# A change to a kernel

A Trainium2 kernel in raw Bass. Each change is traced through the code before it is run; then its result is given, and at the end why.

## The inputs

From the reference program:

~~~python
D_MODEL = 1024
BATCH = 1
SEQ = 256
DEPTH = 1
GRID_W = 64
WIN_H = 8
WIN_W = 16
NA_HEADS = 8
NA_HEAD_DIM = 64
NA_WIDTH = NA_HEADS * NA_HEAD_DIM
SG_GROUPS = 4
SG_GROUP_DIM = 128
SG_WIDTH = SG_GROUPS * SG_GROUP_DIM
SG_CHUNK = 128
IN_COLS = 3 * NA_WIDTH + 2 * SG_WIDTH + 2 * D_MODEL
PEER_HEADS = 8
PEER_N_KEYS = 128
PEER_N_EXPERTS = PEER_N_KEYS * PEER_N_KEYS
PEER_KEY_DIM = 256
PEER_HALF = PEER_KEY_DIM // 2
PEER_TOPK = 16
PEER_BLOCK = 128
DN_ALPHA = (2 * DEPTH) ** 0.25
DN_BETA = (8 * DEPTH) ** -0.25
LN_EPS = 1e-5
kernel_name = "hybrid_natten_sgu_peer_deepnorm"
_drawn_inputs = setup_inputs
def setup_inputs(seed: int = 0) -> dict:
    key = jax.random.key(seed)
    ks = jax.random.split(key, 20)
    f32 = jnp.float32
    nrm = lambda k, shp, sc: jax.random.normal(k, shp, f32) * sc
    L = DEPTH
    return {
        "x": nrm(ks[0], (BATCH, SEQ, D_MODEL), 1.0),
        "w_in": nrm(ks[1], (L, D_MODEL, IN_COLS), D_MODEL ** -0.5),
        "na_rpb": nrm(ks[2], (L, NA_HEADS, 2 * WIN_H - 1, 2 * WIN_W - 1), 0.1),
        "sg_norm_g": 1.0 + nrm(ks[3], (L, SG_WIDTH), 0.02),
        "sg_norm_b": nrm(ks[4], (L, SG_WIDTH), 0.02),
        "sg_spatial_w": nrm(ks[5], (L, SG_GROUPS, SG_CHUNK, SG_CHUNK), SG_CHUNK ** -0.5),
        "sg_spatial_b": 1.0 + nrm(ks[6], (L, SG_GROUPS, SG_CHUNK), 0.02),
        "w_branch_na": nrm(ks[7], (L, NA_WIDTH, D_MODEL), NA_WIDTH ** -0.5),
        "w_branch_sg": nrm(ks[8], (L, SG_WIDTH, D_MODEL), SG_WIDTH ** -0.5),
        "w_out": nrm(ks[9], (L, D_MODEL, D_MODEL), DN_BETA * D_MODEL ** -0.5),
        "ln1_g": 1.0 + nrm(ks[10], (L, D_MODEL), 0.02),
        "ln1_b": nrm(ks[11], (L, D_MODEL), 0.02),
        "peer_wq": nrm(ks[12], (L, D_MODEL, PEER_HEADS * PEER_KEY_DIM), D_MODEL ** -0.5),
        "peer_subkeys1": nrm(ks[13], (L, PEER_N_KEYS, PEER_HALF), PEER_HALF ** -0.5),
        "peer_subkeys2": nrm(ks[14], (L, PEER_N_KEYS, PEER_HALF), PEER_HALF ** -0.5),
        "peer_u": nrm(ks[15], (L, PEER_N_EXPERTS, D_MODEL), D_MODEL ** -0.5),
        "peer_v": nrm(ks[16], (L, PEER_N_EXPERTS, D_MODEL), DN_BETA),
        "ln2_g": 1.0 + nrm(ks[17], (L, D_MODEL), 0.02),
        "ln2_b": nrm(ks[18], (L, D_MODEL), 0.02),
    }
def setup_inputs(seed=0):
    import zlib
    import numpy as np
    out = dict(_drawn_inputs(seed))
    spreads = {}
    factors = {'na_rpb': 2.869,
     'sg_norm_g': 3.716,
     'sg_norm_b': 3.712,
     'sg_spatial_b': 3.512,
     'ln2_g': 2.87,
     'ln2_b': 2.903}
    for name, (base, spread) in spreads.items():
        noise = np.random.default_rng([zlib.crc32(name.encode()), seed]).standard_normal(out[name].shape)
        drawn = base * np.exp(spread * noise) if base else spread * noise
        out[name] = __import__('jax').numpy.asarray(drawn.astype(out[name].dtype))
    for name, factor in factors.items():
        out[name] = (out[name] * factor).astype(out[name].dtype)
    return out
~~~

## The kernel

This version passes the check below. Parts that the changes do not touch are left out, as marked.

~~~python
import math
import concourse.bass as bass
from concourse import mybir
F32 = mybir.dt.float32
F32R = mybir.dt.float32r
U32 = mybir.dt.uint32
ALU = mybir.AluOpType
ACT = mybir.ActivationFunctionType
AX_X = mybir.AxisListType.X
P = 128
D = 1024
T = 256
TB = T // P
KD = D // P
HEADS, DH = 8, 64
# ... lines 16 to 20 left out
KW = W5 // P
# ... lines 22 to 24 left out
TOPK = 16
HALF = TOPK // 2
PAIRS = TOPK + (TOPK - 1) * HALF
SLOTS = PH * TOPK
ALPHA = 2.0 ** 0.25
EPS = 1e-5
LOWEST = -3.0e38
MASKED = -1.0e30
NB = NK
NPRE = 44
GROUP = 4
ROUNDS = (NB - NPRE) // GROUP
BODY = 4
AHEAD = 2
FILLS = 24
FILL_BLOCK = NB - FILLS
ZEROS = 512
STARTING = 15
# ... lines 43 to 49 stand in the diff
JOBS = []
for _c, _n in enumerate(CHUNKS):
    if _n in ("na", "sg"):
        JOBS += [(_n + "0", [2 * _c]), (_n + "1", [2 * _c + 1])]
    else:
        JOBS.append((_n, [2 * _c, 2 * _c + 1]))
JOB = {n: j for j, (n, _) in enumerate(JOBS)}
JOB_OF_HC = {h: j for j, (_, hs) in enumerate(JOBS) for h in hs}
LAST_HC = {j: hs[-1] for j, (_, hs) in enumerate(JOBS)}
# ... lines 59 to 65 stand in the diff
PICKS_AT = {HC["w1"]: [0, 1], HC["w1"] + 1: [2], HC["w2"] + 1: [3, 4], HC["w3"]: [5]}
ROUTE_AT = {HC["w2"]: 0, HC["w3"] + 1: 1}
PICKED = 6
BATCHES = ((0, 1, 0, 1), (1, 2, 0, 1), (0, 2, 1, 2), (0, 2, 2, 4), (0, 2, 4, 6), (0, 2, 6, 8))
EARLY = len(ROUTE_AT)
ORDER = [(0, 0, 0, 16), (1, 0, 0, 16), (0, 1, 0, 16), (1, 1, 0, 16), (0, 2, 0, 16), (1, 2, 0, 8), (0, 3, 0, 16),
         (1, 2, 8, 16), (0, 4, 0, 16), (1, 3, 0, 16), (0, 5, 0, 16), (1, 4, 0, 16), (0, 6, 0, 16), (1, 5, 0, 16),
         (0, 7, 0, 16), (1, 6, 0, 16), (1, 7, 0, 16)]
MOST_HEADS = 2
# ... lines 75 to 92 left out
def hybrid_block(nc, x, w_in, na_rpb, sg_norm_g, sg_norm_b, sg_spatial_w, sg_spatial_b, w_branch_na,
# ... lines 94 to 99 left out
    ident = sb("ident", [P, P], 0)
    iota = sb("iota", [P, P], 512)
    act_hi = sb("act_hi", [P, KD, T], 1 * K1, F32R)
    act_lo = sb("act_lo", [P, KD, T], 9 * K1, F32R)
    xres = sb("xres", [P, TB, D], 17 * K1)
    w_raw = sb("w_raw", [P, 2, 2 * KW * W5], 25 * K1)
    w_hi = sb("w_hi", [P, 2, KW, W5], 57 * K1, F32R)
    w_lo = sb("w_lo", [P, 2, KW, W5], 73 * K1, F32R)
    qT = sb("qT", [P, KW, T], 89 * K1)
    kT = sb("kT", [P, KW, T], 93 * K1)
# ... lines 110 to 117 left out
    bias = sb("bias", [P, HEADS, TB, T], 121 * K1)
    bias_raw = sb("bias_raw", [P, HEADS, TB, BIAS_RUN], 185 * K1)
    mrg_hi = sb("mrg_hi", [P, KD, T], 121 * K1, F32R)
    mrg_lo = sb("mrg_lo", [P, KD, T], 129 * K1, F32R)
    prob = sb("prob", [P, 2, TB, T], 137 * K1)
    probT = sb("probT", [P, 2, TB, T], 141 * K1)
    yna_hi = sb("yna_hi", [P, KW, T], 145 * K1, F32R)
    yna_lo = sb("yna_lo", [P, KW, T], 149 * K1, F32R)
    ysgT_hi = sb("ysgT_hi", [P, KW, T], 153 * K1, F32R)
    ysgT_lo = sb("ysgT_lo", [P, KW, T], 157 * K1, F32R)
    gates = sb("gates", [P, 2 * KD, T], 161 * K1)
    ln1g = sb("ln1g", [P, D], 177 * K1)
    ln1b = sb("ln1b", [P, D], 181 * K1)
    x1T = sb("x1T", [P, KD, T], 129 * K1)
    sk_raw = sb("sk_raw", [P, 2, P], 203 * K1)
    skT = sb("skT", [P, 2, P], 204 * K1)
    pqT = sb("pqT", [P, 2, KW, T], 161 * K1)
# ... lines 135 to 152 left out
    uT_hi = sb("uT_hi", [P, 4, KD, P], 169 * K1, F32R)
    uT_lo = sb("uT_lo", [P, 4, KD, P], 185 * K1, F32R)
    uT_raw = sb("uT_raw", [P, 4, KD, P], 185 * K1)
# ... lines 156 to 176 left out
    gsum = small[:, 52:68]
    ginv = small[:, 68:84]
    column = small[:, 84:86]
    shift = small[:, 86:87]
    ln1gT = small[:, 88:96]
    ln1bT = small[:, 96:104]
    ps = nc.psum_tensor("ps", [P, 8, 512], F32).__enter__()
    weights = nc.dram_tensor("expert_weights", (NB * P, T), F32)
    table = weights.ap()
# ... lines 186 to 195 stand in the diff
             "ysgT_lo_done", "merged_sum", "mrg_hi_done", "mrg_lo_done", "ln_var", "ln_std", "shift_ready", "first_normed", "second_normed", "x1T_done", "scaled", "x1_ready", "ln1T_in",
             "act_hi_done", "act_lo_done", "pq_first", "pqT_first", "key_scores", "sc_copied", "soft_in", "soft_exp", "route_done",
             "zero_set", "zeroed", "scattered0", "scattered1", "g_in0", "g_in1", "g_in2", "g_in3",
             "g_fill_in0", "g_fill_in1", "g_fill_in2", "g_fill_in3", "fill_hid", "fill_done",
             "u_in0", "u_in1", "u_in2", "u_in3", "v_in0", "v_in1", "v_in2", "v_in3", "u_read", "u_turned", "uT_hi_done", "uT_lo_done", "v_hi_done",
             "v_lo_done", "a_done", "act_done", "hid_done", "hid_m", "hid_h", "y_first", "y_half", "y_done", "out_ready",
             "stored", "dve"]
    s = {n: nc.semaphore(n).__enter__() for n in names}
    class Chain:
# ... lines 205 to 210 left out
        def wait(self, n=None):
# ... lines 212 to 214 left out
    def chunk_source(n):
        if n in COL0:
            return w_in[0, :, COL0[n]:COL0[n] + W5].rearrange("(p k) n -> p k n", p=P)
        if n in ("na", "sg"):
            w = w_branch_na if n == "na" else w_branch_sg
            return w[0].rearrange("(k p) n -> p k n", p=P)
        c = int(n[1]) * W5
        if n[0] == "w":
            return peer_wq[0, :, c:c + W5].rearrange("(p k) n -> p k n", p=P)
        return w_out[0, :, c:c + W5].rearrange("(k p) n -> p k n", p=P)
    def half_source(hc):
        c = hc // 2
        raw = w_raw[:, c % 2, :]
        if CHUNKS[c] in ("na", "sg"):
            return raw.rearrange("p (k n) -> p k n", k=KW)[:, :, (hc % 2) * W5:(hc % 2 + 1) * W5]
        return raw.rearrange("p (k n) -> p k n", k=KD)[:, (hc % 2) * KW:(hc % 2 + 1) * KW, :]
# ... lines 231 to 233 left out
    def _(sp):
# ... lines 235 to 238 left out
            per = rows * T // P // ZEROS
            part = table[n * rows:(n + 1) * rows, :].rearrange("(p r k) t -> p r (k t)", p=P, r=per)
            sp.dma_start(part, zeros[:].unsqueeze(1).broadcast_to([P, per, ZEROS])).then_inc(s["zeroed"], 16)
        for c, n in enumerate(CHUNKS):
            if c >= 2:
                sp.wait_ge(s["w_lo_done"], 2 * (c - 1))
            dst = w_raw[:, c % 2, :].rearrange("p (k n) -> p k n", k=KW if n in ("na", "sg") else KD)
            if c == 0:
                sp.dma_start(dst[:, 0:KW // 2, :], chunk_source(n)[:, 0:KW // 2, :]).then_inc(s["w_first"], 16)
# ... lines 248 to 257 stand in the diff
            if c == 2:
                sp.dma_start(bsT, sg_spatial_b[0].rearrange("g p -> p g"),
                             allow_slow_non_contiguous=True).then_inc(s["bs_in"], 16)
                sp.dma_start(sgn_g[:], sg_norm_g[0:1, :].broadcast_to([P, W5])).then_inc(s["sgn_in"], 16)
                sp.dma_start(sgn_b[:], sg_norm_b[0:1, :].broadcast_to([P, W5])).then_inc(s["sgn_in"], 16)
            for n in range(ZERO_AT.get(c, 0)):
                zero_part(sum(ZERO_AT.get(before, 0) for before in range(c)) + n)
            if c == 5:
                sp.dma_start(ln1g[:], ln1_g[0:1, :].broadcast_to([P, D])).then_inc(s["ln1_in"], 16)
                sp.dma_start(ln1b[:], ln1_b[0:1, :].broadcast_to([P, D])).then_inc(s["ln1_in"], 16)
                sp.dma_start(ln1gT, ln1_g[0].rearrange("(p k) -> p k", k=KD)).then_inc(s["ln1T_in"], 16)
                sp.dma_start(ln1bT, ln1_b[0].rearrange("(p k) -> p k", k=KD)).then_inc(s["ln1T_in"], 16)
# ... lines 270 to 280 left out
        def load_fill(f):
            b, place = FILL_BLOCK + (f - GROUP) % FILLS, f % GROUP
# ... lines 283 to 309 left out
        for f in range(GROUP, FILLS):
            sp.wait_ge(s["fill_done"], f - GROUP + 1)
            load_fill(f)
        for k in range(BODY):
            sp.wait_ge(s["fill_done"], FILLS - GROUP + k + 1)
# ... lines 315 to 333 left out
        def whole(i, k):
            return BODY * i + (k - FILLS)
        with sp.Fori(0, FILLS - 2) as i:
            next_inputs(i, mixed, mixed)
        next_inputs(FILLS - 2, mixed, lambda i, k: mixed(i, k) if k < 2 * BODY else whole(i, k))
        with sp.Fori(FILLS - 1, NB // BODY - 2) as i:
# ... lines 340 to 343 left out
        for n, (b, c, w) in enumerate(OUT_PARTS):
            sp.wait_ge(s["out_ready"], n + 1)
            sp.dma_start(out[0, b * P:(b + 1) * P, c:c + w], xres[:, b, c:c + w]).then_inc(s["stored"], 16)
        sp.wait_ge(s["stored"], 16 * len(OUT_PARTS))
    @block.gpsimd
    def _(pool):
        pool.memset(ident[:], 0.0).then_inc(s["pool_done"], 1)
        pool.wait_ge(s["pool_done"], 1)
        pool.affine_select(out=ident[:], in_=ident[:], compare_op=ALU.not_equal, fill=1.0, base=0,
# ... lines 353 to 371 left out
        pool.wait_ge(s["w_in1"], 16)
# ... lines 373 to 398 left out
        for t, h, k0, k1 in ORDER:
            for n, (t0, t1, h0, h1) in enumerate(BATCHES):
                if h == h0 and t == t0 and k0 == 0:
                    pool.wait_ge(s["route_done"], n + 1)
            if h and k0 == 0:
                pool.wait_ge(s[f"scattered{t}"], 16 * TOPK * h)
            for k in range(h * TOPK + k0, h * TOPK + k1):
                pool.indirect_dma_start(
                    out=table_cells, out_offset=bass.IndirectOffsetOnAxis(ap=cell[:, t, k:k + 1], axis=0),
                    in_=gw[:, t, k:k + 1], in_offset=None, compute_op=ALU.add) \
# ... lines 409 to 419 stand in the diff
            act.wait_ge(s["tp_done"], 6)
            act.activation(skT[:].rearrange("p a b -> p (a b)"), ps[:, 5, 0:2 * P], ACT.Copy) \
                .then_inc(s["tp_copied"], 1)
        def free_acc(ins, j):
            ins.then_inc(s[f"acc_free{j % 2}"], 1)
        def evacuate(j):
            name = JOBS[j][0]
            a = acc(j)
            act.wait_ge(s["w_used"], LAST_HC[j] + 1)
            if name in ("q", "k", "v"):
                dst = {"q": qT, "k": kT, "v": v_sb}[name]
                free_acc(act.activation(dst[:].rearrange("p a b -> p (a b)"), a, ACT.Copy), j)
            elif name[0] == "g":
                i = j - JOB["ga0"]
                dst = gates[:, 4 * i:4 * i + 4, :].rearrange("p a b -> p (a b)")
                free_acc(act.activation(dst, a, ACT.Tanh, scale=0.5), j)
            elif name in ("sv", "su"):
                dst = sv_sb if name == "sv" else su_sb
                free_acc(act.activation(dst[:].rearrange("p a b -> p (a b)"), a, ACT.Gelu_apprx_tanh), j)
            elif name in ("w0", "w1", "w2", "w3"):
# ... lines 440 to 443 left out
                free_acc(act.activation(pqT[:, i % 2, m0:KW].rearrange("p a b -> p (a b)"), a[:, m0 * T:KW * T],
                                        ACT.Copy), j)
        def attention_exp(h):
            act.wait_ge(s["max_done"], h + 1)
            for b in range(TB):
                act.activation(prob[:, h % 2, b, :], prob[:, h % 2, b, :], ACT.Exp,
                               bias=rmax[:, 2 * (h % 2) + b:2 * (h % 2) + b + 1],
                               accum_out=rsum[:, 2 * (h % 2) + b:2 * (h % 2) + b + 1]).then_inc(s["exp_done"], 1)
        def copy_probT(h):
# ... lines 453 to 455 left out
            act.activation(probT[:, h % 2].rearrange("p a b -> p (a b)"), ps[:, 5, :], ACT.Copy) \
                .then_inc(s["probT_copied"], 1)
        def yna_split(pair):
            act.wait_ge(s["pv_done"], 2 * pair + 2)
            act.activation(yna_hi[:, pair, :], ps[:, 6, 0:T], ACT.Copy).then_inc(s["yna_hi_done"], 1)
        def ysg_split(b):
            act.wait_ge(s["ysgT_done"], b + 1)
            act.activation(ysgT_hi[:, 2 * b:2 * b + 2, :].rearrange("p a b -> p (a b)"), ps[:, 7, :],
                           ACT.Copy).then_inc(s["ysgT_hi_done"], 1)
# ... lines 465 to 468 left out
        def first_query():
            act.wait_ge(s["pq_first"], 1)
            act.activation(pqT[:, 0, 0:2].rearrange("p a b -> p (a b)"), acc(JOB["w0"])[:, 0:2 * T], ACT.Copy) \
                .then_inc(s["pqT_first"], 1)
        def copy_scores(h0, h1):
            act.wait_ge(s["key_scores"], h1)
            act.activation(sc[:, h0:h1].rearrange("p a b c d -> p (a b c d)"),
                           ps[:, 4 + h0 % 2:5 + (h1 - 1) % 2, :].rearrange("p a b -> p (a b)"),
                           ACT.Copy).then_inc(s["sc_copied"], 1)
        def round_uT(read, banks, dst):
            act.wait_ge(s["u_read"], read + 1)
            act.activation(dst.rearrange("p a b -> p (a b)"), ps[:, banks:banks + 2, :].rearrange("p a b -> p (a b)"),
                           ACT.Copy).then_inc(s["uT_hi_done"], 1)
        def route_exp(n):
            act.wait_ge(s["soft_in"], n + 1)
            t0, t1, h0, h1 = BATCHES[n]
            part = gw[:, t0:t1, h0 * TOPK:h1 * TOPK]
            act.activation(part, part, ACT.Exp).then_inc(s["soft_exp"], 1)
        for hc in range(NHC + 2):
            if hc < NHC:
                c = hc // 2
                if hc == 0:
# ... lines 491 to 504 stand in the diff
            if ROUTE_AT.get(hc) == 0:
                route_exp(0)
            for j in range(len(JOBS)):
                if LAST_HC[j] == hc - 1 and not JOBS[j][0].startswith(("na", "sg", "o")):
                    evacuate(j)
# ... lines 510 to 517 stand in the diff
                yna_split((h - 4) // 2)
            if hc == HC["sv"] + 2:
                sqrt_var(0, TB)
            for b in range(2):
                if hc == YSGT0 + 2 * b + 1:
                    ysg_split(b)
            if hc in (HC["na"] + 2, HC["na"] + 3):
                i = hc - HC["na"] - 2
                act.wait_ge(s["merged_sum"], i + 1)
                act.activation(mrg_hi[:, 4 * i:4 * i + 4, :].rearrange("p a b -> p (a b)"),
                               gates[:, 4 * i:4 * i + 4, :].rearrange("p a b -> p (a b)"), ACT.Copy,
# ... lines 529 to 533 left out
            if hc == HC["w0"]:
                sqrt_var(1, TB)
                act.wait_ge(s["shift_ready"], 1)
                act.activation(xres[:, 1, :], xres[:, 1, :], ACT.Identity, bias=shift, scale=rstd[:, 1:2]) \
                    .then_inc(s["second_normed"], 1)
                act.wait_ge(s["ln1T_in"], 32)
                for k in range(KD):
                    act.wait_ge(s["tp_done"], 6 + k // 2 + 1)
                    act.activation(x1T[:, k, :], ps[:, 4 + k // 2, k % 2 * T:(k % 2 + 1) * T], ACT.Identity,
                                   bias=ln1bT[:, k:k + 1], scale=ln1gT[:, k:k + 1]).then_inc(s["x1T_done"], 1)
            if HC["w0"] + 3 <= hc and (hc - HC["w0"] - 3) % 2 == 0 and (hc - HC["w0"] - 3) // 2 < 4:
                i = (hc - HC["w0"] - 3) // 2
# ... lines 546 to 548 left out
        def gelu(n, bank, b):
            act.wait_ge(s["a_done"], n + 1)
            act.activation(H[:, bass.ds(b * T, T)], ps[:, bank, 0:T], ACT.Gelu_apprx_tanh) \
                .then_inc(s["act_done"], 1)
        def round_turned(turned, slot):
            act.wait_ge(s["u_turned"], turned)
            act.activation(uT_hi[:, slot].rearrange("p a b -> p (a b)"),
                           uT_raw[:, slot].rearrange("p a b -> p (a b)"), ACT.Copy).then_inc(s["uT_hi_done"], 1)
# ... lines 557 to 565 left out
        def main_step(i, k, tail):
            if k < 2:
                round_turned((GROUP - 1) * i + (k + 2), k + 2)
            elif not tail:
# ... lines 570 to 576 left out
        def round_v(m, k, landed):
            act.wait_ge(s[f"v_in{k}"], landed)
            for d in range(2):
                act.activation(v_hi[:, k, d * 512:(d + 1) * 512], v_raw[:, k, d * 512:(d + 1) * 512],
                               ACT.Copy).then_inc(s["v_hi_done"], 1)
# ... lines 582 to 587 left out
        for k in range(BODY):
            round_v(k, k, 16 * (FILLS // GROUP) + 16)
        with act.Fori(1, NB // BODY) as i:
            for k in range(BODY):
                act.wait_ge(s["y_done"], BODY * i + (k - 3))
                round_v(BODY * i + k, k, 16 * i + (16 * (FILLS // GROUP) + 16))
        for t in range(TB):
            act.wait_ge(s["ln_var"], 2 * TB + t + 1)
            act.activation(rstd[:, t:t + 1], mv[:, 2 * t + 1:2 * t + 2], ACT.Sqrt, bias=eps).then_inc(s["ln_std"], 1)
# ... lines 597 to 608 stand in the diff
            ch.wait()
            for t in range(TB):
                dve.bn_aggr(mv[:, 2 * t:2 * t + 2], stats[:, 12 * t:12 * t + 6 * parts]).then_inc(s["ln_var"], 1)
        def normed(n, src, g, b, dst, done, gb_in, parts):
            dve.wait_ge(gb_in, 32)
            dve.wait_ge(s["ln_var"], TB * (n + 1))
            for t in range(TB):
                ch.step(dve.scalar_tensor_tensor(dst[:, t, :], src[:, t, :], mv[:, 2 * t:2 * t + 1], g[:],
                                                 ALU.subtract, ALU.mult))
# ... lines 618 to 621 left out
                for _, c, w in [p for p in parts if p[0] == t]:
                    dve.scalar_tensor_tensor(dst[:, t, c:c + w], dst[:, t, c:c + w], rstd[:, t:t + 1], b[:, c:c + w],
                                             ALU.mult, ALU.add).then_inc(done, 1)
        def logits(h):
# ... lines 626 to 629 left out
            dve.scalar_tensor_tensor(prob[:, h % 2], ps[:, 4, :].rearrange("p (b k) -> p b k", b=TB), DH ** -0.5,
# ... lines 631 to 645 left out
        def yna_split(pair):
            dve.wait_ge(s["yna_hi_done"], pair + 1)
            dve.tensor_tensor(yna_lo[:, pair, :], ps[:, 6, 0:T], yna_hi[:, pair, :].bitcast(F32),
                              ALU.subtract).then_inc(s["yna_lo_done"], 1)
        def gate_spatial(b):
            dve.wait_ge(s["bs_in"], 16)
            dve.wait_ge(s["acc_free%d" % (JOB["su"] % 2)], JOB["su"] // 2 + 1)
            dve.wait_ge(s["mix_done"], b + 1)
            for g in range(GROUPS):
                dve.scalar_tensor_tensor(ysg[:, b, g * P:(g + 1) * P], ps[:, 7, g * P:(g + 1) * P],
                                         bsT[:, g:g + 1], su_sb[:, b, g * P:(g + 1) * P],
                                         ALU.add, ALU.mult).then_inc(s["ysg_done"], 1)
        def ysg_split(b):
            dve.wait_ge(s["ysgT_hi_done"], b + 1)
            hi = ysgT_hi[:, 2 * b:2 * b + 2, :].rearrange("p a b -> p (a b)").bitcast(F32)
            dve.tensor_tensor(ysgT_lo[:, 2 * b:2 * b + 2, :].rearrange("p a b -> p (a b)"),
                              ps[:, 7, :], hi, ALU.subtract).then_inc(s["ysgT_lo_done"], 1)
        def merge(j):
            name = JOBS[j][0]
            dve.wait_ge(s["w_used"], LAST_HC[j] + 1)
# ... lines 666 to 668 left out
            if name[:2] == "sg":
                dve.wait_ge(s[f"acc_free{(JOB['gb1']) % 2}"], JOB["gb1"] // 2 + 1)
                dve.wait_ge(s[f"acc_free{(JOB['gb0']) % 2}"], JOB["gb0"] // 2 + 1)
# ... lines 672 to 678 left out
        def rest_merged(i):
            dve.wait_ge(s["mrg_hi_done"], i + 1)
            hi = mrg_hi[:, 4 * i:4 * i + 4, :].rearrange("p a b -> p (a b)").bitcast(F32)
            dve.scalar_tensor_tensor(mrg_lo[:, 4 * i:4 * i + 4, :].rearrange("p a b -> p (a b)"),
                                     gates[:, 4 * i:4 * i + 4, :].rearrange("p a b -> p (a b)"), 0.5, hi,
                                     ALU.mult, ALU.subtract).then_inc(s["mrg_lo_done"], 1)
        def residual(i):
            j = JOB["o0"] + i
            for t in range(TB):
                if i == 1 and t == 0:
                    dve.wait_ge(s["o1_first"], 1)
                else:
                    dve.wait_ge(s["w_used"], LAST_HC[j] + 1)
                cols = xres[:, t, i * W5:(i + 1) * W5]
                ins = dve.scalar_tensor_tensor(cols, cols, ALPHA, acc(j)[:, t * W5:(t + 1) * W5], ALU.mult, ALU.add)
                if t == 0:
                    ins.then_inc(s["residual"], 1)
                    dve.wait_ge(s["residual"], i + 1)
# ... lines 697 to 699 left out
                row_stats(xres, t, i)
        def complete_rows(t):
            if t == 0:
                dve.wait_ge(s["ln1_in"], 32)
                dve.wait_ge(s["second_normed"], 1)
                dve.wait_ge(s["tp_done"], 10)
            dve.tensor_tensor(xres[:, t, :], xres[:, t, :], ln1g[:], ALU.mult).then_inc(s["scaled"], 1)
            dve.wait_ge(s["scaled"], t + 1)
            dve.tensor_tensor(xres[:, t, :], xres[:, t, :], ln1b[:], ALU.add).then_inc(s["x1_ready"], 1)
# ... lines 709 to 717 left out
        def pick(n):
# ... lines 719 to 722 left out
            else:
                ch.wait()
                c = cand[:, t, :]
                first, second = topv[:, t, h, 0, :], topv[:, t, h, 1, :]
                ch.step(dve.tensor_scalar(c[:, 0:TOPK], second, first[:, 0:1], None, ALU.add))
                ch.step(dve.tensor_tensor(c[:, TOPK:PAIRS].rearrange("p (a b) -> p a b", b=HALF),
                                          free(first, (1, TOPK - 1), (0, HALF), start=1),
# ... lines 730 to 732 left out
        def rest_uT(n, banks, slot):
            dve.wait_ge(s["uT_hi_done"], n + 1)
            dve.tensor_tensor(uT_lo[:, slot].rearrange("p a b -> p (a b)"),
                              ps[:, banks:banks + 2, :].rearrange("p a b -> p (a b)"),
                              uT_hi[:, slot].rearrange("p a b -> p (a b)").bitcast(F32), ALU.subtract) \
# ... lines 738 to 742 left out
        def route(batch, spent):
# ... lines 744 to 746 left out
            ks = slice(hs.start * TOPK, hs.stop * TOPK)
            step = lookup_cost(heads) if batch >= EARLY else 0.0
            ch.wait()
            g4 = gw[:, ts, ks].rearrange("p t (h k) -> p t h k", k=TOPK)
            best = free(cv[:, t0, h0, :], (SLOTS, t1 - t0), (TOPK, heads), (0, TOPK))
            dve.tensor_tensor(g4, cv[:, ts, hs, :], best, ALU.subtract).then_inc(s["soft_in"], 1)
# ... lines 753 to 764 left out
            rows, columns = (chalff[:, f, ts, hs, :].rearrange("p t h k -> p t (h k)") for f in range(2))
# ... lines 766 to 768 left out
            ch.step(dve.tensor_tensor(columns, columns, beyond, ALU.add))
            ch.step(dve.tensor_scalar(rows, rows, 1.0, 0.0, ALU.subtract, ALU.max))
            ch.wait()
            for t in range(t0, t1):
                for f, dst in enumerate((e1f, e2f)):
# ... lines 774 to 785 left out
                    ch.step(dve.tensor_reduce(dst[:, t, ks], same, AX_X, ALU.add))
                    spent = pre_split(spent, step)
            ch.wait()
            ch.step(dve.scalar_tensor_tensor(ids[:, ts, ks], e1f[:, ts, ks], float(NK), e2f[:, ts, ks], ALU.mult, ALU.add))
            ch.wait()
            for t in range(t0, t1):
                ch.step(dve.tensor_scalar(cell[:, t, ks], ids[:, t, ks], float(T), column[:, t:t + 1],
# ... lines 793 to 798 left out
            ch.wait()
            ch.step(dve.reciprocal(inverse, total))
            ch.wait()
            dve.tensor_tensor(g4, g4, inverse.unsqueeze(3).broadcast_to([P, t1 - t0, heads, TOPK]), ALU.mult) \
                .then_inc(s["route_done"], 1)
            return pre_split(spent, step)
        for hc in range(NHC + 2):
            if hc < NHC:
                if hc == 0:
# ... lines 808 to 815 stand in the diff
            if hc in (HC["na"] + 2, HC["na"] + 3):
                rest_merged(hc - HC["na"] - 2)
            for j in range(len(JOBS)):
                if LAST_HC[j] == hc - 1:
                    if JOBS[j][0].startswith(("na", "sg")):
                        merge(j)
                    elif JOBS[j][0].startswith("o"):
                        residual(j - JOB["o0"])
            h = hc - ATT0 - 1
            if 0 <= h < HEADS:
                logits(h)
            if 0 <= h - 1 < HEADS:
                normalise(h - 1)
            if h - 4 >= 1 and (h - 4) % 2 == 1 and h - 4 < HEADS:
                yna_split((h - 4) // 2)
            if hc == HC["sv"] + 2:
                dve.wait_ge(s["acc_free%d" % (JOB["sv"] % 2)], JOB["sv"] // 2 + 1)
# ... lines 833 to 835 left out
            if hc == HC["sv"] + 3:
# ... lines 837 to 842 left out
            if hc == HC["w0"]:
# ... lines 844 to 849 left out
                dve.tensor_scalar(xres[:, 0, :], xres[:, 0, :], mv[:, 0:1], rstd[:, 0:1], ALU.subtract,
                                  ALU.mult).then_inc(s["first_normed"], 1)
                for g in range(4):
                    hi = act_hi[:, 2 * g:2 * g + 2, :]
                    dve.wait_ge(s["x1T_done"], 2 * g + 2)
                    dve.tensor_copy(hi, x1T[:, 2 * g:2 * g + 2, :]).then_inc(s["act_hi_done"], 1)
                    dve.wait_ge(s["act_hi_done"], 4 + g + 1)
                    dve.tensor_tensor(act_lo[:, 2 * g:2 * g + 2, :], x1T[:, 2 * g:2 * g + 2, :], hi.bitcast(F32),
                                      ALU.subtract).then_inc(s["act_lo_done"], 1)
# ... lines 859 to 861 left out
            if HC["w0"] < hc <= HC["w0"] + TB:
                complete_rows(hc - HC["w0"] - 1)
# ... lines 864 to 874 left out
        def turn(n, slot, landed):
            dve.wait_ge(s[f"u_in{slot}"], landed)
            dve.wait_ge(s["a_done"], n - 3)
            dve.transpose(uT_raw[:, slot].rearrange("p k (c i) -> p c k i", c=NQ),
                          u_raw[:, slot, :].rearrange("p (c j k) -> p c k j", c=NQ, k=KD)).then_inc(s["u_turned"], 1)
        def rest_turned(n, slot):
            dve.wait_ge(s["uT_hi_done"], n + 1)
            dve.tensor_tensor(uT_lo[:, slot].rearrange("p a b -> p (a b)"),
                              uT_raw[:, slot].rearrange("p a b -> p (a b)"),
                              uT_hi[:, slot].rearrange("p a b -> p (a b)").bitcast(F32), ALU.subtract) \
# ... lines 885 to 902 left out
        with dve.Fori(1, FILLS // GROUP) as i:
            for k in range(GROUP):
                fill_hidden(GROUP * i + (FILL_BLOCK - GROUP + k), k, 16 * i + 16)
        def rest_v(m, slot):
            for d in range(2):
                dve.wait_ge(s["v_hi_done"], 2 * m + d + 1)
                dve.tensor_tensor(v_lo[:, slot, d * 512:(d + 1) * 512], v_raw[:, slot, d * 512:(d + 1) * 512],
                                  v_hi[:, slot, d * 512:(d + 1) * 512].bitcast(F32),
                                  ALU.subtract).then_inc(s["v_lo_done"], 1)
        def hidden(m, b, place, landed, head, second):
# ... lines 913 to 922 left out
            dve.tensor_tensor(hid_lo[:, slot, c:T], cells, hid_hi[:, slot, c:T].bitcast(F32),
                              ALU.subtract).then_inc(s["hid_done"], 1)
        def four(i, head, mixed, ahead=4):
            for k in range(BODY):
                b = BODY * i + (k - FILLS) if not mixed else 3 * i + k if k < 3 else i + FILL_BLOCK
# ... lines 928 to 933 left out
        dve.wait_ge(s["fill_done"], FILLS)
        four(0, True, True)
        dve.wait_ge(s["act_done"], NB)
        with dve.Fori(1, FILLS) as i:
            four(i, False, True)
        with dve.Fori(FILLS, NB // BODY - 1) as i:
            four(i, False, False)
        four(NB // BODY - 1, False, False, BODY - AHEAD)
        def second_residual(t, c, w):
            cols = xres[:, t, c:c + w]
            ch.step(dve.scalar_tensor_tensor(cols, cols, ALPHA, ps[:, 2 * t:2 * t + 2, :].rearrange("p a b -> p (a b)")[:, c:c + w],
                                             ALU.mult, ALU.add))
            ch.wait()
            for q in range(c // 512, (c + w) // 512):
                row_stats(xres, t, q)
# ... lines 949 to 951 left out
        def centre(t):
            dve.wait_ge(s["ln_var"], 2 * TB + t + 1)
            ch.step(dve.scalar_tensor_tensor(xres[:, t, :], xres[:, t, :], mv[:, 2 * t:2 * t + 1], ln2g[:],
                                             ALU.subtract, ALU.mult))
        def scale(t):
# ... lines 957 to 959 left out
            for _, c, w in [p for p in OUT_PARTS if p[0] == t]:
                dve.scalar_tensor_tensor(xres[:, t, c:c + w], xres[:, t, c:c + w], rstd[:, t:t + 1], ln2b[:, c:c + w],
# ... lines 962 to 977 left out
    def _(pe):
        pe.wait_ge(s["ident_ready"], 3)
        def columns(ap, k):
            return ap.rearrange("p (c k) -> p c k", k=KD)[:, :, k]
        def transpose_rows(ready, wait_free):
            for t, g in ((t, g) for t in range(TB) for g in range(4)):
                if g == 0:
                    if t == 0:
                        wait_free()
                    pe.wait_ge(*ready[t])
                for k in range(2):
                    ins = pe.transpose(ps[:, 4 + g, k * T + t * P:k * T + (t + 1) * P],
                                       columns(xres[:, t, :], 2 * g + k), ident[:])
                if t == TB - 1:
                    ins.then_inc(s["tp_done"], 1)
        def keep_busy(turns):
# ... lines 994 to 1002 stand in the diff
            ins.then_inc(s["tp_done"], 1)
            pe.wait_ge(s["sk_in"], 32)
            for f in range(2):
                ins = pe.transpose(ps[:, 5, f * P:(f + 1) * P], sk_raw[:, f, :], ident[:])
            ins.then_inc(s["tp_done"], 1)
        def scores(h):
            pe.wait_ge(s["acc_free1"], 1)
            if h == 0:
                pe.wait_ge(s["tp_copied"], 2)
            else:
                pe.wait_ge(s["logit_done"], h)
            p0 = DH * (h % 2)
            for b in range(TB):
                ins = pe.matmul(ps[:, 4, b * T:(b + 1) * T], qT[p0:p0 + DH, h // 2, b * P:(b + 1) * P],
                                kT[p0:p0 + DH, h // 2, :], start=True, stop=True)
            ins.then_inc(s["score_done"], 1)
        def transpose_probs(h):
            pe.wait_ge(s["prob_ready"], 2 * h + 2)
            if h >= 1:
                pe.wait_ge(s["probT_copied"], h)
            for kb in range(TB):
                for b in range(TB):
                    ins = pe.transpose(ps[:, 5, kb * T + b * P:kb * T + (b + 1) * P],
                                       prob[:, h % 2, b, kb * P:(kb + 1) * P], ident[:])
            ins.then_inc(s["probT_done"], 1)
        def times_v(h):
            pe.wait_ge(s["probT_copied"], h + 1)
            pe.wait_ge(s["acc_free0"], 2)
# ... lines 1031 to 1033 left out
            for kb in range(TB):
                ins = pe.matmul(ps[p0:p0 + DH, 6, 0:T], v_sb[:, kb, h * DH:(h + 1) * DH], probT[:, h % 2, kb, :],
                                start=(kb == 0), stop=(kb == TB - 1))
            ins.then_inc(s["pv_done"], 1)
        def mix(b):
# ... lines 1039 to 1041 left out
            for g in range(GROUPS):
                ins = pe.matmul(ps[:, 7, g * P:(g + 1) * P], wsT[:, g, :], sv_sb[:, b, g * P:(g + 1) * P],
                                start=True, stop=True)
            ins.then_inc(s["mix_done"], 1)
        def transpose_ysg(b2):
# ... lines 1047 to 1049 left out
            for k in range(2):
                for t in range(TB):
                    g = 2 * b2 + k
                    ins = pe.transpose(ps[:, 7, k * T + t * P:k * T + (t + 1) * P],
                                       ysg[:, t, g * P:(g + 1) * P], ident[:])
            ins.then_inc(s["ysgT_done"], 1)
        def key_scores(h):
            i = h // 2
            j = JOB["w0"] + i
            if h == 0:
                pe.wait_ge(s["pqT_first"], 1)
                pe.wait_ge(s["act_lo_done"], 8)
            elif h % 2 == 0 or h == 1:
# ... lines 1063 to 1065 left out
            for t in range(TB):
                for f in range(2):
                    c = (t * 2 + f) * NK
                    ins = pe.matmul(ps[:, 4 + h % 2, c:c + NK], pqT[:, i % 2, 2 * (h % 2) + f, t * P:(t + 1) * P],
                                    skT[:, f, :], start=True, stop=True)
            ins.then_inc(s["key_scores"], 1)
        def transpose_u(landed, slot, banks):
            pe.wait_ge(s[f"u_in{slot}"], landed)
            for k in range(KD):
                ins = pe.transpose(ps[:, banks + k // 4, (k % 4) * P:(k % 4 + 1) * P],
                                   columns(u_raw[:, slot, :], k), ident[:])
            ins.then_inc(s["u_read"], 1)
        for hc in range(NHC + 2):
            if hc == NHC - 1:
                pe.wait_ge(s["act_lo_done"], 8)
                transpose_u(16, 0, 6)
                pe.wait_ge(s[f"acc_free{JOB['w2'] % 2}"], JOB["w2"] // 2 + 1)
                transpose_u(16, 1, 2)
            if hc < NHC:
                j = JOB_OF_HC[hc]
                name, hcs = JOBS[j]
                first = hc == hcs[0]
                if first and j >= 2:
                    pe.wait_ge(s[f"acc_free{j % 2}"], j // 2)
                if name in ("na0", "sg0"):
                    n = {"na0": ("yna_lo_done", HEADS // 2), "sg0": ("ysgT_lo_done", 2)}[name]
                    pe.wait_ge(s[n[0]], n[1])
                if name == "o0" and first:
# ... lines 1094 to 1104 stand in the diff
                if name in ("sg0", "sg1"):
                    a_hi, a_lo = ysgT_hi, ysgT_lo
                k0 = KW * hcs.index(hc)
                natural = name in ("v", "sv", "su", "o0", "o1")
# ... lines 1109 to 1119 stand in the diff
                        for part in range(3):
                            ah = (a_hi, a_lo, a_hi)[part]
                            wh = (w_hi, w_hi, w_lo)[part]
                            if natural:
                                dst = a[:, m * W5:(m + 1) * W5]
                                l = ah[:, k0 + k, m * P:(m + 1) * P]
                                r = wh[:, slot, k, :]
                                opens = first and k == 0 and part == 0
                            else:
                                dst = a[:, m * T:(m + 1) * T]
                                l = wh[:, slot, k, m * P:(m + 1) * P]
                                r = ah[:, k0 + k, :]
                                opens = first and k == 0 and part == 0 and m % 2 == 0
                            ins = pe.matmul(dst, l, r, start=opens, stop=(hc == hcs[-1] and k == KW - 1 and part == 2),
                                            skip_group_check=True)
                    if name == "o1" and hc == hcs[-1] and m == 0:
                        ins.then_inc(s["o1_first"], 1)
                    if name == "w0" and hc == hcs[-1] and m == 1:
                        ins.then_inc(s["pq_first"], 1)
                    if name == "w0" and hc == hcs[-1] and m == 2:
                        key_scores(0)
                    if name == "w1" and first and m == 1:
                        key_scores(1)
                ins.then_inc(s["w_used"], 1)
            if hc == 1:
                transpose_constants()
            h = hc - ATT0
            if 0 <= h < HEADS:
                scores(h)
            if 0 <= h - 2 < HEADS:
                transpose_probs(h - 2)
            if 0 <= h - 4 < HEADS:
# ... lines 1152 to 1157 left out
            if hc == HC["o1"] + 1:
                def free_banks():
                    pe.wait_ge(s["ysgT_lo_done"], 2)
                    pe.wait_ge(s["yna_lo_done"], HEADS // 2)
                    pe.wait_ge(s["probT_copied"], HEADS)
                    keep_busy(NORMING)
                transpose_rows([(s["first_normed"], 1), (s["second_normed"], 1)], free_banks)
            if hc >= HC["w0"] + 4 and (hc - HC["w0"]) % 2 == 0:
                for h in range(hc - HC["w0"] - 2, hc - HC["w0"]):
                    key_scores(h)
        def expert_inputs(slot, bank):
            for k in range(KD):
                for part in range(3):
                    ins = pe.matmul(ps[:, bank, 0:T], (uT_hi, uT_hi, uT_lo)[part][:, slot, k, :],
                                    (act_hi, act_lo, act_hi)[part][:, k, :],
                                    start=(k == 0 and part == 0), stop=(k == KD - 1 and part == 2))
# ... lines 1174 to 1198 left out
        def fill(i, opens=False):
            for k in range(GROUP):
                pe.wait_ge(s["fill_hid"], GROUP * i + (k + 1))
                pe.wait_ge(s[f"v_in{k}"], 16 * i + 16)
                for d in range(2):
                    ins = pe.matmul(ps[:, d, :], g_fill[:, k, :], v_raw[:, k, d * 512:(d + 1) * 512],
# ... lines 1205 to 1207 left out
        with pe.Fori(1, FILLS // GROUP) as i:
            fill(i)
        def expert_outputs(m, k, t, opens=False, closes=False, halves=(0, 1)):
            for part in range(3):
                h = (hid_hi, hid_lo, hid_hi)[part][:, k, t * P:(t + 1) * P]
                v = (v_hi, v_hi, v_lo)[part]
                for d in halves:
                    ins = pe.matmul(ps[:, 2 * t + d, :], h, v[:, k, d * 512:(d + 1) * 512],
# ... lines 1216 to 1228 left out
        with pe.Fori(1, FILLS) as i:
            four(i, True)
        with pe.Fori(FILLS, NB // BODY - 1) as i:
# ... lines 1232 to 1271 left out
~~~

## The check

Each version is built for the chip and then run in the instruction-level simulator with its race detector on. The run must end, and the outputs must be finite and agree with the reference within bounds. A version can fail by a data race, a semaphore race, a deadlock, NaN or inf, wrong values, a read of memory that it has not written, or a refusal by the build. The simulator fills memory that was never written with NaN and refuses most reads of bytes that still belong to an earlier tile.

## Change 1, to the kernel above

~~~diff
--- before.py
+++ after.py
@@ -43,7 +43,7 @@
 NORMING = 30
 ZERO_DMAS = 16
 ZERO_AT = {c: 2 if c in (7, 9, 11, 13) else 1 for c in range(4, 16)}
-CHUNKS = ["q", "k", "v", "sv", "su", "ga0", "ga1", "gb0", "gb1", "sg", "na", "o0", "o1", "w0", "w1", "w2", "w3"]
+CHUNKS = ["v", "q", "k", "sv", "su", "ga0", "ga1", "gb0", "gb1", "sg", "na", "o0", "o1", "w0", "w1", "w2", "w3"]
 COL0 = {"q": 0, "k": W5, "v": 2 * W5, "su": 3 * W5, "sv": 4 * W5,
         "ga0": 5 * W5, "ga1": 6 * W5, "gb0": 7 * W5, "gb1": 8 * W5}
 NHC = 2 * len(CHUNKS)
@@ -59,7 +59,7 @@
 HC = {n: 2 * c for c, n in enumerate(CHUNKS)}
 BIAS_HEADS = ((0, 2), (2, 5), (5, HEADS))
 BIAS_RUN = (ROWS - 1) * RPB_W + GRID_W
-ATT0 = HC["v"] + 2
+ATT0 = HC["k"] + 2
 MIX0 = HC["sv"] + 5
 YSGT0 = MIX0 + 3
 OUT_PARTS = [(0, 0, D), (1, 0, D // 2), (1, D // 2, D // 2)]
@@ -186,10 +186,14 @@
     table_cells = table.rearrange("e t -> (e t)").unsqueeze(1)
     def block_of(n):
         return NB - NPRE // 2 + n if n < NPRE // 2 else n - NPRE // 2
+    def turned_inputs(half, t):
+        return ps[:, 4 + 2 * t + half, :].rearrange("p (k q) -> p k q", q=P)
+    def inputs_of(dst, half, t):
+        return dst[:, 4 * half:4 * half + 4, t * P:(t + 1) * P]
     def acc(j):
         return ps[:, 2 * (j % 2):2 * (j % 2) + 2, :].rearrange("p a b -> p (a b)")
     names = ["x_in0", "x_in1", "rpb_in0", "rpb_in1", "rpb_in2", "ws_in", "bs_in", "sgn_in", "ln1_in", "sk_in", "ln2_in",
-             "w_first", "w_second", "w_hi_first", "w_lo_first", "w_in0", "w_in1", "w_hi_done", "w_lo_done", "w_used", "o1_first", "residual", "acc_free0", "acc_free1",
+             "w_first", "w_second", "w_third", "c1_first", "w_hi_first", "w_lo_first", "w_hi_third", "w_lo_third", "w_in0", "w_in1", "w_hi_done", "w_lo_done", "w_used", "o1_first", "residual", "acc_free0", "acc_free1",
              "pool_done", "mask_done", "ident_ready", "tp_done", "tp_copied", "score_done", "logit_done",
              "max_done", "exp_done", "prob_ready", "probT_done", "probT_copied", "pv_done", "yna_hi_done",
              "yna_lo_done", "mix_done", "sgln_done", "ysg_done", "ysgT_done", "ysgT_hi_done",
@@ -248,10 +252,15 @@
                 for t in range(TB):
                     sp.dma_start(xres[:, t, :], x[0, t * P:(t + 1) * P, :]).then_inc(s[f"x_in{t}"], 16)
                 sp.dma_start(dst[:, KW // 2:KW, :], chunk_source(n)[:, KW // 2:KW, :]).then_inc(s["w_second"], 16)
-                sp.dma_start(dst[:, KW:KD, :], chunk_source(n)[:, KW:KD, :]).then_inc(s["w_in0"], 16)
+                k6 = KW + KW // 2
+                sp.dma_start(dst[:, KW:k6, :], chunk_source(n)[:, KW:k6, :]).then_inc(s["w_third"], 16)
+                sp.dma_start(dst[:, k6:KD, :], chunk_source(n)[:, k6:KD, :]).then_inc(s["w_in0"], 16)
+            elif c == 1:
+                sp.dma_start(dst[:, 0:KW, :], chunk_source(n)[:, 0:KW, :]).then_inc(s["c1_first"], 16)
+                sp.dma_start(dst[:, KW:KD, :], chunk_source(n)[:, KW:KD, :]).then_inc(s["w_in1"], 16)
             else:
                 sp.dma_start(dst, chunk_source(n)).then_inc(s[f"w_in{c % 2}"], 16)
-            if c == 0:
+            if c == 1:
                 sp.dma_start(ws_raw[:], sg_spatial_w[0].rearrange("g p q -> p g q")).then_inc(s["ws_in"], 16)
                 sp.dma_start(sk_raw[:, 0, :], peer_subkeys1[0]).then_inc(s["sk_in"], 16)
                 sp.dma_start(sk_raw[:, 1, :], peer_subkeys2[0]).then_inc(s["sk_in"], 16)
@@ -409,11 +418,10 @@
                     .then_inc(s[f"scattered{t}"], 16)
     @block.scalar
     def _(act):
-        def split_act(n, first_tp):
-            for g in range(4):
-                act.wait_ge(s["tp_done"], first_tp + g + 1)
-                act.activation(act_hi[:, 2 * g:2 * g + 2, :].rearrange("p a b -> p (a b)"), ps[:, 4 + g, :],
-                               ACT.Copy).then_inc(s["act_hi_done"], 1)
+        def round_inputs(half):
+            for t in range(TB):
+                act.wait_ge(s["tp_done"], 2 * t + half + 1)
+                act.activation(inputs_of(act_hi, half, t), turned_inputs(half, t), ACT.Copy).then_inc(s["act_hi_done"], 1)
         def copy_constants():
             act.wait_ge(s["tp_done"], 5)
             act.activation(wsT[:].rearrange("p a b -> p (a b)"), ps[:, 4, :], ACT.Copy).then_inc(s["tp_copied"], 1)
@@ -491,14 +499,24 @@
                     act.wait_ge(s["w_first"], 16)
                     act.activation(w_hi[:, 0, 0:KW // 2], half_source(0)[:, 0:KW // 2], ACT.Copy) \
                         .then_inc(s["w_hi_first"], 1)
-                    split_act(0, 0)
+                    round_inputs(0)
                     act.wait_ge(s["w_second"], 16)
+                elif hc == 1:
+                    round_inputs(1)
+                    act.wait_ge(s["w_third"], 16)
+                    act.activation(w_hi[:, 1, 0:KW // 2], half_source(1)[:, 0:KW // 2], ACT.Copy) \
+                        .then_inc(s["w_hi_third"], 1)
+                    act.wait_ge(s["w_in0"], 16)
+                elif hc == 2:
+                    act.wait_ge(s["c1_first"], 16)
                 else:
                     act.wait_ge(s[f"w_in{c % 2}"], 16 * (c // 2 + 1))
                 if hc >= 2:
                     act.wait_ge(s["w_used"], hc - 1)
-                k0 = 0 if hc else KW // 2
+                k0 = KW // 2 if hc < 2 else 0
                 act.activation(w_hi[:, hc % 2, k0:KW], half_source(hc)[:, k0:KW], ACT.Copy).then_inc(s["w_hi_done"], 1)
+            if 0 <= hc - ATT0 - 2 < HEADS:
+                attention_exp(hc - ATT0 - 2)
             if hc == HC["w1"]:
                 first_query()
                 copy_scores(0, 1)
@@ -510,8 +528,6 @@
             if hc == 3:
                 copy_constants()
             h = hc - ATT0 - 1
-            if 0 <= h < HEADS:
-                attention_exp(h)
             if 0 <= h - 2 < HEADS:
                 copy_probT(h - 2)
             if h - 4 >= 1 and (h - 4) % 2 == 1 and h - 4 < HEADS:
@@ -597,12 +613,11 @@
     @block.vector
     def _(dve):
         ch = Chain(dve, s["dve"])
-        def split_act(first_tp, first_hi):
-            for g in range(4):
-                dve.wait_ge(s["act_hi_done"], first_hi + g + 1)
-                dst = act_lo[:, 2 * g:2 * g + 2, :].rearrange("p a b -> p (a b)")
-                hi = act_hi[:, 2 * g:2 * g + 2, :].rearrange("p a b -> p (a b)").bitcast(F32)
-                dve.tensor_tensor(dst, ps[:, 4 + g, :], hi, ALU.subtract).then_inc(s["act_lo_done"], 1)
+        def rest_of_inputs(half):
+            for t in range(TB):
+                dve.wait_ge(s["act_hi_done"], 2 * half + t + 1)
+                dve.tensor_tensor(inputs_of(act_lo, half, t), turned_inputs(half, t),
+                                  inputs_of(act_hi, half, t).bitcast(F32), ALU.subtract).then_inc(s["act_lo_done"], 1)
         def row_stats(src, t, q):
             ch.step(dve.bn_stats(stats[:, 12 * t + 6 * q:12 * t + 6 * q + 6], src[:, t, 512 * q:512 * q + 512]))
         def means_and_variances(parts):
@@ -808,8 +823,13 @@
                     dve.wait_ge(s["w_hi_first"], 1)
                     dve.tensor_tensor(w_lo[:, 0, 0:KW // 2], half_source(0)[:, 0:KW // 2],
                                       w_hi[:, 0, 0:KW // 2].bitcast(F32), ALU.subtract).then_inc(s["w_lo_first"], 1)
-                    split_act(0, 0)
-                k0 = 0 if hc else KW // 2
+                    rest_of_inputs(0)
+                if hc == 1:
+                    rest_of_inputs(1)
+                    dve.wait_ge(s["w_hi_third"], 1)
+                    dve.tensor_tensor(w_lo[:, 1, 0:KW // 2], half_source(1)[:, 0:KW // 2],
+                                      w_hi[:, 1, 0:KW // 2].bitcast(F32), ALU.subtract).then_inc(s["w_lo_third"], 1)
+                k0 = KW // 2 if hc < 2 else 0
                 dve.wait_ge(s["w_hi_done"], hc + 1)
                 dve.tensor_tensor(w_lo[:, hc % 2, k0:KW], half_source(hc)[:, k0:KW], w_hi[:, hc % 2, k0:KW].bitcast(F32),
                                   ALU.subtract).then_inc(s["w_lo_done"], 1)
@@ -994,9 +1014,14 @@
             for _ in range(turns):
                 pe.transpose(ps[:, 7, 3 * P:4 * P], ident[:], ident[:])
         keep_busy(STARTING)
-        transpose_rows([(s[f"x_in{t}"], 16) for t in range(TB)], lambda: None)
+        for t in range(TB):
+            pe.wait_ge(s[f"x_in{t}"], 16)
+            for half in range(2):
+                for k in range(4):
+                    ins = pe.transpose(turned_inputs(half, t)[:, k], columns(xres[:, t, :], 4 * half + k), ident[:])
+                ins.then_inc(s["tp_done"], 1)
         def transpose_constants():
-            pe.wait_ge(s["act_lo_done"], 2)
+            pe.wait_ge(s["act_lo_done"], 4)
             pe.wait_ge(s["ws_in"], 16)
             for g in range(GROUPS):
                 ins = pe.transpose(ps[:, 4, g * P:(g + 1) * P], ws_raw[:, g, :], ident[:])
@@ -1094,11 +1119,9 @@
                     pe.wait_ge(s["mrg_lo_done"], 1)
                 if name == "o0" and not first:
                     pe.wait_ge(s["mrg_lo_done"], 2)
-                if name == "q":
-                    pe.wait_ge(s["act_lo_done"], 1 if first else 4)
                 if name == "w0" and not first:
                     pe.wait_ge(s["act_lo_done"], 8)
-                if hc:
+                if hc >= 2:
                     pe.wait_ge(s["w_lo_done"], hc + 1)
                 a_hi, a_lo = {"n": (yna_hi, yna_lo), "s": (act_hi, act_lo), "o": (mrg_hi, mrg_lo)} \
                     .get(name[0], (act_hi, act_lo))
@@ -1109,11 +1132,15 @@
                 a = acc(j)
                 slot = hc % 2
                 columns_of = range(TB if natural else 4)
-                for m, ks in [(m, range(KW)) for m in columns_of] if hc not in (0, HC["w0"]) else \
+                for m, ks in [(m, range(KW)) for m in columns_of] if hc not in (0, 1, HC["w0"]) else \
                         [(m, range(k, k + KW // 2)) for k in (0, KW // 2) for m in columns_of]:
-                    if hc == 0 and m == 0:
-                        pe.wait_ge(s["w_lo_first" if ks.start == 0 else "w_lo_done"], 1)
-                        pe.wait_ge(s["act_lo_done"], 1 + ks.start // 2)
+                    if hc < 2 and m == 0:
+                        if ks.start:
+                            pe.wait_ge(s["w_lo_done"], hc + 1)
+                        else:
+                            pe.wait_ge(s["w_lo_third" if hc else "w_lo_first"], 1)
+                    if hc < 2 and ks.start == 0:
+                        pe.wait_ge(s["act_lo_done"], 2 * hc + m + 1)
                     if hc == HC["w0"] and m == 0:
                         pe.wait_ge(s["act_lo_done"], 5 + ks.start // 2)
                     for k in ks:
~~~

### Trace

1. The diff, in order.
   - `CHUNKS` becomes v, q, k; `ATT0 = HC["k"] + 2`.
   - `turned_inputs` and `inputs_of` are added: banks 4 to 7, four k blocks per half.
   - Names `w_third`, `c1_first`, `w_hi_third`, `w_lo_third` are added.
   - SP: chunk 0 arrives in four pieces, chunk 1 in two; the constant loads move to `c == 1`.
   - ACT: `round_inputs(half)` replaces `split_act`; hc 1 is split; hc 2 waits on `c1_first`; `attention_exp` moves one hc later and ahead of the evacuations.
   - DVE: `rest_of_inputs`; a third piece in hc 1.
   - PE: x transposes go row block by row block; `transpose_constants` waits for `act_lo_done` 4; the matmul waits of hc 0 and 1 change.

2. Numbering. JOBS now starts v=0, q=1, k=2, sv=3, su=4. HC is v=0, q=2, k=4, sv=6. ATT0 is 4+2=6, as before (v was at 4). `acc(j)` uses banks 0-1 for even j and 2-3 for odd j, so v and k increment `acc_free0`, while q increments `acc_free1`.

3. Input transposes. Bank is 4+2t+half: t=0 fills 4 then 5, t=1 fills 6 then 7, with `tp_done` reaching 1, 2, 3, 4. `round_inputs(0)` waits for `2 * t + half + 1` = 1 and 3; `round_inputs(1)` waits for 2 and 4. The order of `act_hi_done` is (half 0,t0), (0,t1), (1,t0), (1,t1), and `rest_of_inputs` waits for 1, 2 then 3, 4. That matches. Each block is 4x128 fp32 = 2 KiB, one bank. `keep_busy` writes part of bank 7 earlier on the same PE, whose matmuls complete in program order by the Trainium skill's TensorE page. Closed.

4. Constants. `transpose_constants` overwrites banks 4 and 5. Their last readers are the DVE subtractions numbered 1 and 3 in `act_lo_done`; the wait is for 4. `tp_done` goes to 5 and 6, which `copy_constants` waits for. Later waits start at 7, unchanged. Closed.

5. Chunk 0 on PE. v is natural, so m is the row block t. At hc 0, ks 0-1: `w_lo_first` 1, then `act_lo_done` 1 for m=0 and 2 for m=1, covering k 0-3 of each block. At ks 2-3, `w_lo_done` 1. At hc 1, `w_lo_third` 1, `act_lo_done` 3 and 4, then `w_lo_done` 2. The ACT pieces wait for `w_first`, `w_second`, `w_third`, `w_in0`, each 16 for one DMA. In DRAM terms `(p k)` rows match `columns(..., 4 * half + k)`. `opens` holds for k=0, part=0 for each m, and each m has its own bank. Does anything in the split leave a piece unconverted? Indices 0-1 and 2-3 of both slots are written. No.

6. Chunk 1. `c1_first` 16 precedes hc 2's rounding; hc 3 waits for `w_in1` 16. Chunk 3 waits for 32 and its load is gated by `w_lo_done` 4, so no mixing of increments. The slot reuse at hc 2 waits for `w_used` 1, which follows all hc 0 matmuls. Closed.

7. `attention_exp`. exp(h) now runs in ACT's hc = h+8 after `w_hi_done` h+9. It waits for `max_done` h+1, tied to `logits(h)` in DVE's hc h+7. `normalise(h)` runs in DVE's hc h+8, after the w_lo step that needs only `w_hi_done` h+9, already issued. PE's `transpose_probs(h)` is at hc h+8, and `copy_probT(h)` in ACT's hc h+9. No cycle shows. For h=7, hc is 15, within the loop. The bodies of `logits` and `normalise` are partly left out, so their slot waits cannot be checked further.

8. Users of v, q and k results under the new job numbers. `times_v` has `pe.wait_ge(s["acc_free0"], 2)`. Before, that counted q then v; now it counts v then k, so v_sb is covered.

9. `scores(0)` begins `pe.wait_ge(s["acc_free1"], 1)`. Before, the first `acc_free1` increment was k's evacuation, with q's before it on ACT. Now it is q's evacuation. Who orders kT? Its writer is `evacuate(2)`, issued where `LAST_HC[j] == hc - 1`, LAST_HC=5, so in ACT's hc 6. It increments `acc_free0` to 2. `scores(0)` runs in PE's hc 6 and reads `kT[p0:p0 + DH, h // 2, :]`.

10. Indirect paths for h=0. PE's hc 6 is job 3, first: `acc_free1` ≥ 3 // 2 = 1, again q. It then waits for `w_lo_done` 7, from DVE after `w_hi_done` 7. ACT issues that w_hi copy before `evacuate(2)` in hc 6, so it proves nothing about the evacuation. `tp_copied` 2 comes from ACT's hc 3. The sv matmuls depend on act_hi, act_lo and w only. `acc_free0` ≥ 2 is first required by job 4 at PE hc 8, and by `times_v` at hc 10. PE's in-order queue does not help, as the producer is ACT.

11. By hand: PE ends hc 5, `w_used` = 6. ACT passes `act.wait_ge(s["w_used"], 6)` and copies 1024 columns into kT; PE meanwhile runs the 24 sv matmuls and then `scores(0)`. The copy may well finish first in time, so the values may be right, but no semaphore connects the write of kT with the read. The Trainium skill's overview says engines run in parallel and unsynchronised concurrent access to the same memory is a hazard. qT is ordered by `acc_free1` ≥ 1. If the copy were late, kT would be stale or unwritten, a further symptom of the same fault.

12. `scores(1)` waits for `logit_done` 1, which follows scores(0), and also names no k evacuation. The transposed inputs and the split chunk pieces hold. The one fault is the unordered kT write against the read at hc 6. It stands on every schedule for a detector that judges by ordering, so the forecast is a data race on kT, ahead of any NaN or wrong value that timing might bring.

Verdict before the run: it fails with a data race (chance of passing: 6 in 100).

### Result

The version failed with a data race.

~~~text
RaceCondition: Single-core race (core 0)
READ(kT_58) without proper synchronization with prior op WRITE(kT_58) which is Activation instruction #18, but this READ is only synchronized with Activation instructions through #17.
Prior Instruction I-1751 : ACT Activation wait:S[w_used]>=6 out=[dt.float32@kT_58_set:[[1024, 128], [1, 1024]]] in=[dt.float32@ps_set:[[4096, 128], [1, 1024]], 0, 1, 0] func=ActivationFunctionType.Copy  update:S[acc_free0]++1
Current Instruction I-4244 :  PE Matmult wait:S[tp_copied]>=2 out=[dt.float32@ps_set+2048:[[4096, 128], [1, 256]]] in=[dt.float32@kT_58_set:[[1024, 64], [1, 256]], dt.float32@qT_57_set:[[1024, 64], [1, 128]]] start_tensor_calc=True stop_tensor_calc=True tile_size=(64, 128) tile_position=(0, 0) 
~~~

## Trying a fix

Step 9 found this. The message's ACT writer of `kT`, #18, updates `acc_free0`, while the PE read in `scores` is ordered only through #17. A repair can wait for `acc_free0` 2, counting v then k; `times_v` already has that count, but runs later.

~~~diff
--- before.py
+++ after.py
@@ -1032,4 +1032,5 @@
             ins.then_inc(s["tp_done"], 1)
         def scores(h):
+            pe.wait_ge(s["acc_free0"], 2)
             pe.wait_ge(s["acc_free1"], 1)
             if h == 0:
~~~

Count 2 of `acc_free0` comes from `evacuate(2)`, so `kT` is written before `scores(0)` reads it; the kept `acc_free1` wait covers `qT`. That evacuation needs only `w_used` 6, which PE has signalled at the end of hc 5, so no cycle arises. No tile or semaphore is added. The remaining risk is a later fault around the moved `attention_exp`, whose partners `logits` and `normalise` are partly left out; its printed waits are consistent. Chance of passing: 88 in 100.

The patched version passed the check.

The run confirms that the order was the missing part; the patched version was not run on a chip. It cures the fault with no more order than `scores(0)` needs, and gives up only its freedom to overlap the `kT` copy. The wait could also stand in the `h == 0` branch. "Needs only `w_used` 6" is false: ACT's queue first passes hc 6's waits for `w_in1` 32 and `w_used` 5.

## Why change 1 failed

The rule is that a read must be synchronised with the prior write; by the Trainium skill's overview, engines run in parallel and are ordered only by semaphores. Before the change k was job 1, so the wait in `scores` counted k's evacuation, and q's had gone earlier on the in-order ACT queue.

A chip would have the same missing order. The copy's own wait is for `w_used` 6, which PE signals before its 24 sv matmuls of that step, so it likely finishes first; with a late copy PE would read bytes of `kT` that do not yet hold the keys (not run).

The trace in hindsight. Steps 9 and 10 decided it, and they hold: the literal wait had passed from k's evacuation to q's, and no indirect path reached the copy. Step 7 rested partly on left-out bodies of `logits` and `normalise`; the pass of the patched version, which keeps the moved `attention_exp`, shows no checker fault there. That pass likewise supports steps 3 to 6 on the split inputs and chunks. The trace named no independent second fault.

To carry over. When jobs that share counting semaphores, here by index parity, are reordered, recompute for every literal wait such as `acc_free1` at 1 which job's increment meets it, and whether each buffer read afterwards was written at or before that increment or is ordered by another wait.
